# A change to a kernel

A Trainium2 kernel in raw Bass. Each change is traced through the code before it is run; then its result is given, and at the end why.

## The inputs

From the reference program:

~~~python
D_MODEL = 1024
BATCH = 1
SEQ = 512
DEPTH = 1
CHUNK = 64
N_HEADS_A = 4
HEAD_DIM_A = 64
WIDTH_A = N_HEADS_A * 2 * HEAD_DIM_A
Q_BLOCK = 128
N_HEADS_B = 8
HEAD_DIM_B = 64
WIDTH_B = N_HEADS_B * HEAD_DIM_B
N_PREV_CHUNKS = 8
REL_CLIP = 128
IN_COLS = 3 * WIDTH_A + 3 * WIDTH_B + 2 * D_MODEL
N_EXPERTS = 32
TOP_K = 4
D_FF = 1024
SWIGLU_ALPHA = 1.702
SWIGLU_LIMIT = 7.0
EXPERT_BLOCK = 128
DEEPNORM_ALPHA = (2 * DEPTH) ** 0.25
DEEPNORM_BETA = (8 * DEPTH) ** -0.25
LN_EPS = 1e-5
HEAD_DIM = D_MODEL // 16
NSA_HEADS = 6
NSA_KV_GROUPS = 2
NSA_HPG = NSA_HEADS // NSA_KV_GROUPS
CMP_BLOCK = 32
CMP_STRIDE = 16
CMP_HIDDEN = 2 * HEAD_DIM
SLC_BLOCK = 64
SLC_TOPN = 16
WINDOW = 512
NSA_QBLOCK = 64
FORCE_BONUS = 1000.0
NEG_BIG = -1e30
LB_FLOOR = 1e-30
SB_HEADS = 4
SB_QBLOCK = 128
HG_HEADS = 6
HG_KDIM = HEAD_DIM
HG_VDIM = HEAD_DIM
HG_CHUNK = 64
NUM_BUCKETS = 32
MAX_DISTANCE = 128
D_NSA = NSA_HEADS * HEAD_DIM
D_KV = NSA_KV_GROUPS * HEAD_DIM
D_SB = SB_HEADS * HEAD_DIM
def setup_inputs(seed=0):
    out = dict(first_inputs(seed))
    for name, value in second_inputs(seed + 1).items():
        if name != "x":
            out[name + "_2"] = value
    return out
def setup_inputs(seed=0):
    import zlib
    import numpy as np
    out = dict(_drawn_inputs(seed))
    spreads = {}
    factors = {'b_gate': 8.0,
     'lambda_q1': 24.477,
     'lambda_k1': 3.869,
     'lambda_q2': 4.906,
     'lambda_k2': 6.718,
     'subln_w': 5.452,
     'rel_bias': 8.0,
     'w_branch_b': 3.459,
     'b_router': 8.0,
     'b_exp_in': 8.0,
     'b_exp_out': 8.0,
     'cmp_pos_2': 8.0,
     'w_ck1_2': 5.547,
     'w_ck2_2': 5.529,
     'hg_norm_w_2': 5.943,
     'rel_bias_2': 5.089,
     'ln_b_2': 2.667}
    for name, (base, spread) in spreads.items():
        noise = np.random.default_rng([zlib.crc32(name.encode()), seed]).standard_normal(out[name].shape)
        drawn = base * np.exp(spread * noise) if base else spread * noise
        out[name] = jnp.asarray(drawn.astype(out[name].dtype))
    for name, factor in factors.items():
        out[name] = (out[name] * factor).astype(out[name].dtype)
    return out
~~~

## The kernel

This version passes the check below. Parts that the changes do not touch are left out, as marked.

~~~python
import concourse.bass as bass
from concourse import mybir
from contextlib import ExitStack
F32 = mybir.dt.float32
BF16 = mybir.dt.bfloat16
F32R = mybir.dt.float32r
I32 = mybir.dt.int32
U32 = mybir.dt.uint32
ALU = mybir.AluOpType
ACT = mybir.ActivationFunctionType
AX = mybir.AxisListType
ds = bass.ds
P = 128
D = 1024
S = 512
NT = S // P
NK = D // P
NEG = -1e30
# ... lines 19 to 22 left out
HD = 64
# ... lines 24 to 30 left out
C_ID, C_GT, C_LT, C_ONE, C_IOTA, C_DIST, C_P, C_END = 0, 128, 256, 384, 512, 640, 1152, 1160
Q2, KC2, VC2, KS2, VS2, KW2, VW2, G2, Z2 = 0, 384, 512, 640, 768, 896, 1024, 1152, 1170
SBQ, SBK, SBV, SBZ = 1554, 1810, 2066, 2322
HGQ, HGF, HGI, HGZ = 2578, 2962, 3346, 3730
NSA_J = 3
N_CMP = 31
BW = 896
def column_tiles(w, first, width=P):
# ... lines 39 to 41 left out
HG_UNITS, HG_W = 3, 384
def overlaid(nc, stack, name, shape):
    whole = stack.enter_context(nc.sbuf_tensor(name, shape, F32))
# ... lines 45 to 48 left out
class Stage:
# ... lines 50 to 56 left out
    def sb(self, name, shape, dt=F32):
        return self.stack.enter_context(self.nc.sbuf_tensor(f"{self.name}_{name}", shape, dt))
    def overlaid(self, name, shape):
        return overlaid(self.nc, self.stack, f"{self.name}_{name}", shape)
    def sem(self, name):
        if self.spent is None:
            return self.stack.enter_context(self.nc.semaphore(f"{self.name}_{name}"))
        self.spent.append(self.nc.alloc_semaphore(f"{self.name}_{name}"))
        return self.spent[-1]
# ... lines 66 to 73 left out
    def counted(self, **counts):
        for name, count in counts.items():
            self.done[name] += count
# ... lines 77 to 80 left out
    def __init__(self, hi, lo, whole=None):
        self.hi, self.lo, self.whole = hi, lo, whole
    def __getitem__(self, key):
        return Split(self.hi[key], self.lo[key])
def split_product(nc, out, lhs, rhs, start, stop):
    nc.tensor.matmul(out, lhs.hi, rhs.hi, start=start, stop=False)
    nc.tensor.matmul(out, lhs.hi, rhs.lo, start=False, stop=False)
    return nc.tensor.matmul(out, lhs.lo, rhs.hi, start=False, stop=stop)
def split_lower(engine, raw, upper, lower):
    return engine.tensor_tensor(lower, raw, upper.bitcast(F32), ALU.subtract)
NORM_SEMS = ("gain_in", "shift_in", "var_ready", "std_ready", "normed", "transposed", "copied", "hi_copied")
# ... lines 92 to 118 left out
        gain_in, shift_in, var_ready, std_ready, normed, transposed, copied, hi_copied = (k.norm[x] for x in NORM_SEMS)
# ... lines 120 to 189 left out
    k.norm.counted(var_ready=1)
# ... lines 191 to 211 left out
            load_ahead(sp, k, column_tiles(A["w_in"][0], 2 * WA, 512))
# ... lines 213 to 256 left out
        self.tiles, self.n = tiles, len(tiles)
# ... lines 258 to 262 left out
    b = dict(scores=st.sb("scores", [P, 4, S]), pt=st.sb("pt", [P, 3, S]), nm=st.sb("nm", [P, 4]),
             l=st.sb("l", [P, 4]), tiles_done=k.attention.done["scored"], out_done=k.attention.done["out_copied"])
    b.update((name, k.attention[name]) for name in ATTENTION_SEMS)
    return b
def attention_pe(nc, pe, k, items, b, u, between=()):
    N, between = items.n, list(between)
    per_step = -(-len(between) // (N + PV_LAG - BETWEEN_LAG))
    at = b["tiles_done"] + u * N
# ... lines 271 to 292 left out
            if it["first"] and (n == 0 or items.tiles[n - 1]["i"] != it["i"]):
# ... lines 294 to 301 left out
def attention_dve(nc, dve, k, items, b, u, copy_out):
    N = items.n
    at = b["tiles_done"] + u * N
# ... lines 305 to 322 left out
                nc.vector.scalar_tensor_tensor(out=e, in0=it["bias"](u), scalar=0.1 * NEG, in1=e,
                                               op0=ALU.is_gt, op1=ALU.mult)
# ... lines 325 to 334 left out
def attention_act(nc, act, k, items, b, u):
    N = items.n
    at = b["tiles_done"] + u * N
    for t in range(N + COPY_LAG):
        if t < N:
            s = b["scores"][:, t % 4, 0:items.tiles[t]["keys"]]
# ... lines 341 to 365 left out
UNIT_SEMS = ("w_in", "w_hi", "w_split", "projected", "evacuated", "v_hi", "v_lo", "v_ps", "v_sb", "zeroed")
def heads_stage(nc, name, k, units, load, projections, items, values, place, copy_out, keys=None):
    with Stage(nc, name) as st:
# ... lines 369 to 372 left out
        w_in, w_hi, w_split, projected, evacuated, v_hi, v_lo, v_ps, v_sb, zeroed = (k.units[x] for x in UNIT_SEMS)
# ... lines 374 to 398 left out
        def _(pe):
            def project(u, n, c):
                if c == 0:
                    pe.wait_ge(w_split, split0 + u * projections + n + 1)
                last = split_product(nc, k.bank[BANKS[n]][:, :], w[:, n, c, :], k.x_parts[:, c, :],
                                     c == 0, c == NK - 1)
                if c == NK - 1:
                    last.then_inc(projected, 1)
# ... lines 407 to 426 left out
        def _(act):
# ... lines 428 to 440 left out
            with act.Fori(0, units) as u:
                act.wait_ge(projected, projected0 + u * projections + projections)
                for m in range(2):
                    rows = slice(HD * m, HD * m + HD)
                    last = nc.scalar.activation(place["q"][m][rows, :], k.bank[BANKS[0]][rows, :], ACT.Copy,
                                                scale=HD ** -0.5)
# ... lines 447 to 451 left out
        def _(dve):
            if values is not None:
                for h in range(4):
                    dve.wait_ge(v_hi, v0 + h + 1)
                    part = slice(2 * h, 2 * h + 2)
# ... lines 457 to 471 left out
    k.attention.counted(scored=units * items.n, out_copied=units * NT)
    k.units.counted(w_in=16 * k.loads_per_unit * units, w_split=units * projections, projected=units * projections,
                    evacuated=2 * units, zeroed=1, v_hi=NT if values is not None else 0)
def first_attention_stage(nc, name, k, w, first_q, first_k, bias, shared_v, scale, out):
    with Stage(nc, name + "_heads") as st:
        q, kt = [st.sb(f"q{m}", [P, S]) for m in range(2)], st.sb("kt", [P, S])
        v = st.sb("v", [P, NT, 512])
        width = P if shared_v else HD
        tiles = []
        for i in range(NT):
            for m in range(2):
                col = 0 if shared_v else HD * m
                tiles.append(dict(
                    i=i, keys=(i + 1) * P, q=q[m][:, i * P:(i + 1) * P], kt=kt[:, 0:(i + 1) * P],
                    bias=lambda u, i=i, m=m: bias(u, m, (NT - 1 - i) * P, (i + 1) * P),
                    v=lambda u, j, col=col: v[:, ds(j, 1), ds(u * P + col, width)].rearrange("p o n -> p (o n)"),
                    out=(col, width), first=m == 0 or not shared_v, last=m == 1 or not shared_v, masked=False,
                    scale=lambda u, m=m: scale(m)))
# ... lines 490 to 495 left out
        heads_stage(nc, name, k, 4, load, 2, Items(tiles), v, dict(q=q), copy_out, keys=kt[:, :])
HEADS_SEMS = ("ready", "transposed", "sum_ready", "std_ready", "weight_in", "weight_ready", "tile_out")
def transpose_heads_stage(nc, name, k, o, o_t, heads=0, weight=None, eps=LN_EPS, factor=1.0, ahead=None):
    width = o.shape[2]
    tiles = width // P
    n, t0 = k.heads.done["ready"], k.heads.done["transposed"]
    with Stage(nc, name) as st:
        ready, transposed, sum_ready, std_ready, weight_in, weight_ready, tile_out = (
            k.heads[x] for x in HEADS_SEMS)
        parts = isinstance(o_t, Split)
# ... lines 506 to 564 left out
    k.heads.counted(transposed=tiles, ready=1 if heads else 0)
# ... lines 566 to 569 left out
def merge_stage(nc, k, A, oa_t, ob_t, m_t):
# ... lines 571 to 573 left out
    with Stage(nc, "merge") as st:
# ... lines 575 to 580 left out
        w_in = [st.sem("w0_in"), st.sem("w1_in")]
# ... lines 582 to 599 left out
        def _(pool):
            def split(p, f):
# ... lines 602 to 721 left out
    k.output.counted(w0_in=1)
# ... lines 723 to 729 left out
def route_stage(nc, k, A, r):
    with Stage(nc, "route", k.spent) as st:
# ... lines 732 to 744 left out
        before = st.sb("before", [P, MAX_BLOCKS, NE])
        slots, token, row, isnone = (st.sb(n, [P, MAX_BLOCKS]) for n in ("slots", "token", "row", "isnone"))
        token_i = st.sb("token_i", [P, MAX_BLOCKS], I32)
        w_in, logits_ps = st.sem("w_in"), st.sem("logits_ps")
        exped, chosen_ready, counted = (st.sem(n) for n in ("exped", "chosen_ready", "counted"))
# ... lines 750 to 758 left out
        def _(sp):
            sp.dma_start(wr[:, :, :], A["w_router"][0].rearrange("(k p) n -> p k n", p=P)).then_inc(w_in, 16)
            sp.dma_start(br[:, :], row_broadcast(A["b_router"][0])).then_inc(w_in, 16)
            for g in range(3):
                rows = full[32 * g:32 * g + 32, :]
# ... lines 764 to 904 left out
    k.split.counted(lo_ready=1)
def experts_stage(nc, k, A, r):
    with Stage(nc, "moe", k.spent) as st:
# ... lines 908 to 917 left out
        used, hi_ready, lo_ready = st.sem("used"), st.sem("hi_ready"), st.sem("lo_ready")
        x_ps, x_hi_ready, x_lo_ready, sel_ready = (st.sem(n) for n in ("x_ps", "x_hi_ready", "x_lo_ready", "sel_ready"))
        g_ready, sg_ready, a_ready = (st.sem(n) for n in ("g_ready", "sg_ready", "a_ready"))
# ... lines 921 to 925 left out
        def each_block(eng, body, before=None):
# ... lines 927 to 1026 left out
        def _(act):
# ... lines 1028 to 1039 left out
            def body(q, p, j):
                for h in range(HALVES):
# ... lines 1042 to 1054 left out
                    if h in (5, 9):
                        half = (5, 9).index(h)
# ... lines 1057 to 1064 left out
        def _(dve):
            def tokens_lo(j):
                for half in range(2):
                    part = slice(4 * half, 4 * half + 4)
# ... lines 1069 to 1089 left out
            def activations_lo(j, half):
                part = slice(4 * half, 4 * half + 4)
# ... lines 1092 to 1113 left out
def combine_stage(nc, k, r, x):
    with Stage(nc, "combine") as st:
        ys = [st.sb(f"ys{i}", [P, TOPK, D]) for i in range(NT - 1)]
        first_added = st.sem("first_added")
        y_in = [st.sem(f"y{i}_in") for i in range(NT)]
        rows = k.y_slots[0:SLOTS, :].rearrange("(i p c) n -> i p c n", p=P, c=TOPK)
        block = st.block()
        @block.sync
        def _(sp):
            for i in range(NT):
                if i == NT - 1:
                    sp.wait_ge(first_added, 1)
                for c in (0, 2):
                    sp.dma_start(ys[i % (NT - 1)][:, c:c + 2, :], rows[i][:, c:c + 2, :]).then_inc(y_in[i], 16)
# ... lines 1128 to 1142 left out
def nsa_keys_stage(nc, k, A, n, scratch):
    w2 = A["w_in_2"][0]
    NW = P + (Z2 - VW2)
    h0, l0, p0, w0, c0 = (k.split.done[x] for x in ("hi_ready", "lo_ready", "projected", "w_in", "copied"))
    with Stage(nc, "nsakv") as st:
# ... lines 1148 to 1161 left out
        w_in, pos_in, table_in = k.split["w_in"], st.sem("pos_in"), st.sem("table_in")
        c1_in = [st.sem("ck1_in"), st.sem("cv1_in")]
        hi_ready, lo_ready = k.split["hi_ready"], k.split["lo_ready"]
        projected, evacuated, blocks = k.split["projected"], k.split["copied"], st.sem("blocks")
        hid_ps, arg_ready, tanh_ready, hid_ready = (st.sem(x) for x in ("hid_ps", "arg_ready", "tanh_ready", "hid_ready"))
        cmp_ps, nat_ps = st.sem("cmp_ps"), st.sem("nat_ps")
        block = st.block()
        @block.sync
        def _(sp):
# ... lines 1171 to 1176 left out
            sp.wait_ge(projected, p0 + 3)
            for g in range(2):
                sp.dma_start(w1[1][HD * g:HD * g + HD, :, :],
                             A["w_cv1_2"][0].rearrange("(l d) h -> d l h", d=HD)).then_inc(c1_in[1], 16)
            sp.wait_ge(table_in, 16)
        @block.scalar
        def _(act):
# ... lines 1184 to 1187 left out
            for g in range(2):
                act.dma_start(w1[0][HD * g:HD * g + HD, :, :],
                              A["w_ck1_2"][0].rearrange("(l d) h -> d l h", d=HD)).then_inc(c1_in[0], 16)
# ... lines 1191 to 1193 left out
            for c in range(4):
                if c == 3:
                    act.wait_ge(w_in, w0 + 48)
                nc.scalar.copy(up[c][:, :, :], raws[c]).then_inc(hi_ready, 1)
            nc.scalar.copy(up_nat[:, :, :], wnat[:, :, :]).then_inc(hi_ready, 1)
            for c, dst in enumerate((src[0], src[1], n.ks_t, n.kw_t)):
                act.wait_ge(projected, p0 + c + 1)
                nc.scalar.copy(dst[:, :], k.bank[c][:, :]).then_inc(evacuated, 1)
# ... lines 1202 to 1208 left out
            nc.scalar.activation(th[:, :], t[:, :], ACT.Tanh, scale=0.7978845608028654).then_inc(tanh_ready, 1)
        @block.tensor
        def _(pe):
            for c in range(4):
                pe.wait_ge(lo_ready, l0 + c + 1)
                for f in range(NK):
                    last = split_product(nc, k.bank[c][:, :], w[c][:, f, :], k.x_parts[:, f, :], f == 0, f == NK - 1)
                last.then_inc(projected, 1)
            pe.wait_ge(lo_ready, l0 + 5)
# ... lines 1218 to 1222 left out
            pe.wait_ge(evacuated, c0 + 4)
            for c in range(2):
                pe.wait_ge(c1_in[c], (64, 32)[c])
                pe.wait_ge(blocks, c + 1)
                for g, bank in enumerate((2, 3)):
                    rows, cols = slice(HD * g, HD * g + HD), slice(c * N_CMP, (c + 1) * N_CMP)
                    for l in range(32):
                        last = nc.tensor.matmul(k.bank[bank][:, cols], w1[c][rows, l, :], blk[c][rows, l, :],
# ... lines 1231 to 1233 left out
            for g in range(2):
                nc.tensor.matmul(k.bank[0][HD * g:HD * g + HD, 0:N_CMP], wc2[0][:, :],
                                 act_h[:, g * N_CMP:(g + 1) * N_CMP], start=True, stop=True)
                last = nc.tensor.matmul(k.bank[1][0:N_CMP, HD * g:HD * g + HD],
# ... lines 1238 to 1241 left out
        def _(dve):
            for c in range(4):
                dve.wait_ge(hi_ready, h0 + c + 1)
                split_lower(nc.vector, raws[c], up[c][:, :, :], w[c].lo).then_inc(lo_ready, 1)
            dve.wait_ge(hi_ready, h0 + 5)
            split_lower(nc.vector, wnat[:, :, :], up_nat[:, :, :], w_nat.lo).then_inc(lo_ready, 1)
            dve.wait_ge(pos_in, 32)
            for c in range(2):
                dve.wait_ge(evacuated, c0 + c + 1)
                by_block = src[c][:, :].rearrange("p (n b) -> p b n", b=16)
                for a in range(2):
                    last = nc.vector.tensor_tensor(
                        blk[c][:, 16 * a:16 * a + 16, :], by_block[:, :, a:a + N_CMP],
                        pos[:, 16 * a:16 * a + 16].unsqueeze(2).to_broadcast([P, 16, N_CMP]), ALU.add)
                last.then_inc(blocks, 1)
            dve.wait_ge(hid_ps, 1)
            for g, bank in enumerate((2, 3)):
                nc.vector.tensor_copy(hid[:, :].rearrange("p (c g n) -> p c g n", c=2, g=2)[:, :, g, :],
                                      k.bank[bank][:, 0:2 * N_CMP].rearrange("p (c n) -> p c n", c=2))
            dve.drain()
            nc.vector.tensor_tensor(t[:, :], hid[:, :], hid[:, :], ALU.mult)
            dve.drain()
            nc.vector.tensor_scalar(t[:, :], t[:, :], 0.044715, 1.0, ALU.mult, ALU.add)
            dve.drain()
            nc.vector.tensor_tensor(t[:, :], t[:, :], hid[:, :], ALU.mult).then_inc(arg_ready, 1)
            dve.wait_ge(tanh_ready, 1)
            nc.vector.tensor_scalar(th[:, :], th[:, :], 1.0, 0.5, ALU.add, ALU.mult)
            dve.drain()
            nc.vector.tensor_tensor(act_h[:, :], th[:, :], hid[:, :], ALU.mult).then_inc(hid_ready, 1)
            dve.wait_ge(cmp_ps, 1)
            nc.vector.tensor_copy(n.kc_t[:, :], k.bank[0][:, 0:N_CMP])
            nc.vector.tensor_copy(n.vc[:, :], k.bank[1][0:N_CMP, 0:P])
    k.split.counted(hi_ready=5, lo_ready=5, projected=4, w_in=48, copied=4)
def nsa_attention_stage(nc, k, A, n, out):
    w2 = A["w_in_2"][0]
    with Stage(nc, "nsa_heads") as st:
        q = [st.sb(f"q{g}", [P, S]) for g in range(2)]
        tiles = []
        for i in range(NT):
            for g in range(2):
                for br in range(3):
                    keys = N_CMP if br == 0 else (i + 1) * P
                    kt = (n.kc_t, n.ks_t, n.kw_t)[br]
                    if br == 0:
                        first = BW - 481 - P * i
                        cols = slice(first, first + 16 * (N_CMP - 1) + 1, 16)
                    else:
                        cols = slice((NT - 1 - i) * P, S)
                    if br == 0:
                        def value(u, j, g=g):
                            return n.vc[0:N_CMP, HD * g:HD * g + HD]
                    else:
                        def value(u, j, g=g, v=(None, n.vs, n.vw)[br]):
                            return v[:, j, HD * g:HD * g + HD]
                    tiles.append(dict(
                        i=i, keys=keys, q=q[g][:, i * P:(i + 1) * P], kt=kt[:, 0:keys],
                        bias=lambda u, g=g, cols=cols: n.table[:, ds(u + 3 * g, 1), cols]
                            .rearrange("p o n -> p (o n)"),
                        v=value, out=(HD * g, HD), first=br == 0, last=br == 2, masked=br == 0 and i == 0,
                        scale=lambda u, i=i, c=9 * g + br: n.gates[:, i, ds(u * 3 + c, 1)]))
        out4 = out.rearrange("p i (g d) -> p i g d", g=2)
        def load(sp, u, raw):
            return [sp.dma_start(raw[:, 0, :, HD * g:HD * g + HD], column_tiles(w2, Q2 + 192 * g + u * HD, HD))
                    for g in range(2)]
        def copy_out(u, i):
            return nc.vector.tensor_copy(out4[:, i, :, ds(u * HD, HD)],
                                         k.bank[5 + i % 2][:, 0:P].rearrange("p (g d) -> p g d", g=2))
        k.loads_per_unit = 2
        heads_stage(nc, "nsa", k, NSA_J, load, 1, Items(tiles), None, dict(q=q), copy_out)
def negative_abs(nc, out, x, floor):
    return nc.vector.scalar_tensor_tensor(out=out, in0=floor, scalar=2.0, in1=x, op0=ALU.mult, op1=ALU.subtract)
# ... lines 1313 to 1336 stand in the diff
            sp.wait_ge(projected, p0 + 4)
# ... lines 1338 to 1470 stand in the diff
    with Stage(nc, "hgates") as st:
        raw_q, q_lower = st.overlaid("raw_q", [P, NK, HG_W])
        raws = [k.ahead[:, :, 0:HG_W], raw_q[:, :, :], k.ahead[:, :, 0:HG_W]]
        lowers = [k.ahead_lower[:, :, 0:HG_W], q_lower[:, :, :], k.ahead_lower[:, :, 0:HG_W]]
        up = [st.sb(f"up{x}", [P, NK, HG_W], F32R)[:, :, :] for x in "fq"]
        up.append(up[0])
        w = [Split(u, lower) for u, lower in zip(up, lowers)]
        ls, t1, t2 = h.qe, h.kd_t, h.kd
        zeros = st.sb("zeros", [P, P])
        q_in, v_in, hi_ready, lo_ready = k.split["w_in"], k.split["late_in"], k.split["hi_ready"], k.split["lo_ready"]
        arg_ready, act_done, kd_ps = (st.sem(x) for x in ("arg_ready", "act_done", "kd_ps"))
        projected, q_sb = k.split["projected"], k.split["copied"]
        edge_exp, kd_ready = st.sem("edge_exp"), st.sem("kd_ready")
        block = st.block()
        @block.sync
        def _(sp):
            sp.dma_start(raws[1], column_tiles(w2, HGQ, HG_W)).then_inc(q_in, 16)
            sp.wait_ge(projected, p0 + HG_UNITS)
            sp.dma_start(raws[2], column_tiles(w2, HGI, HG_W)).then_inc(v_in, 16)
        @block.tensor
        def _(pe):
            for n in range(2):
                pe.wait_ge(lo_ready, l0 + n + 1)
                for u in range(HG_UNITS):
                    for c in range(NK):
                        last = split_product(nc, k.bank[3 * n + u][:, :], w[n][:, c, u * P:(u + 1) * P],
                                             k.x_parts[:, c, :], c == 0, c == NK - 1)
                    last.then_inc(projected, 1)
            pe.wait_ge(lo_ready, l0 + 3)
            for i, bank in enumerate((6, 7, 3, 4)):
                if i == 2:
                    pe.wait_ge(q_sb, c0 + HG_UNITS)
                for c in range(NK):
                    last = split_product(nc, k.bank[bank][:, 0:HG_W], k.x_parts[:, c, i * P:(i + 1) * P],
                                         w[2][:, c, :], c == 0, c == NK - 1)
                last.then_inc(projected, 1)
            pe.wait_ge(kd_ready, 1)
            for u in range(HG_UNITS):
                for c in range(NT):
                    last = nc.tensor.transpose(k.bank[u][:, c * P:(c + 1) * P], h.kd[:, u, c * P:(c + 1) * P], k.ident)
                last.then_inc(kd_ps, 1)
        @block.scalar
        def _(act):
            for n, loaded in enumerate(((k.ahead_in, ahead_loads), (q_in, w0 + 16))):
                act.wait_ge(*loaded)
                nc.scalar.copy(up[n], raws[n]).then_inc(hi_ready, 1)
            act.wait_ge(arg_ready, 1)
            nc.scalar.activation(t1[:, :, :], t1[:, :, :], ACT.Exp)
            act.drain()
            nc.scalar.activation(t1[:, :, :], t1[:, :, :], ACT.Ln, bias=1.0).then_inc(act_done, 1)
            act.wait_ge(v_in, 16)
            nc.scalar.copy(up[2], raws[2]).then_inc(hi_ready, 1)
            for u in range(HG_UNITS):
                act.wait_ge(projected, p0 + HG_UNITS + u + 1)
                nc.scalar.copy(h.q[:, u, :], k.bank[3 + u][:, :]).then_inc(q_sb, 1)
            act.wait_ge(arg_ready, 2)
            nc.scalar.activation(t2[:, :, :], t2[:, :, :], ACT.Exp)
            nc.scalar.activation(h.key[:, :, :], h.key[:, :, :], ACT.Exp)
            act.drain()
            nc.scalar.activation(t2[:, :, :], t2[:, :, :], ACT.Ln, bias=1.0).then_inc(act_done, 1)
            for i, bank in enumerate((6, 7, 3, 4)):
                act.wait_ge(projected, p0 + 2 * HG_UNITS + i + 1)
                nc.scalar.copy(h.v[:, i, :], k.bank[bank][:, 0:HG_W])
            act.wait_ge(arg_ready, 3)
            nc.scalar.activation(h.kd[:, :, :], h.kd[:, :, :], ACT.Exp)
            nc.scalar.activation(h.eb[:, :, :], h.b[:, :, :], ACT.Exp).then_inc(edge_exp, 1)
            for u in range(HG_UNITS):
                act.wait_ge(kd_ps, u + 1)
                nc.scalar.copy(h.kd_t[:, u, :], k.bank[u][:, :])
        @block.vector
        def _(dve):
            nc.vector.memset(zeros[:, :], 0.0)
            def lower(n):
                dve.wait_ge(hi_ready, h0 + n + 1)
                split_lower(nc.vector, raws[n], up[n], w[n].lo).then_inc(lo_ready, 1)
            lower(0)
            lower(1)
            for u in range(HG_UNITS):
                dve.wait_ge(projected, p0 + u + 1)
                nc.vector.tensor_scalar(ls[:, u, :], k.bank[u][:, :], 0.0, None, ALU.min)
                dve.drain()
                negative_abs(nc, t1[:, u, :], k.bank[u][:, :], ls[:, u, :])
                nc.vector.tensor_tensor(h.key[:, u, :], ls[:, u, :], k.bank[u][:, :], ALU.subtract)
# ... lines 1554 to 1556 left out
            nc.vector.tensor_tensor(ls[:, :, :], ls[:, :, :], t1[:, :, :], ALU.subtract)
            nc.vector.tensor_tensor(h.key[:, :, :], h.key[:, :, :], t1[:, :, :], ALU.subtract)
            dve.drain()
            nc.vector.tensor_scalar(t1[:, :, :], ls[:, :, :], LOG_FLOOR, None, ALU.subtract)
# ... lines 1561 to 1579 left out
            dve.wait_ge(q_sb, c0 + HG_UNITS)
            nc.vector.tensor_tensor(h.qe[:, :, :], h.eb[:, :, :], h.q[:, :, :], ALU.mult)
    k.split.counted(hi_ready=3, lo_ready=3, projected=2 * HG_UNITS + NT, w_in=16, copied=HG_UNITS)
def hgrn_stage(nc, k, h, out):
    LEVELS = 8
    with Stage(nc, "hg") as st:
# ... lines 1586 to 1590 left out
        kd_t, qe, picked = st.sb("kd_t", [P, S]), st.sb("qe", [P, S]), st.sem("picked")
        diff_ready, lev_exp, lev_ready, lev_ps, lev_done = (st.sem(x) for x in (
            "diff_ready", "lev_exp", "lev_ready", "lev_ps", "lev_done"))
        grown, states_ready, o_ps, o_sb = (st.sem(x) for x in ("grown", "states_ready", "o_ps", "o_sb"))
        block = st.block()
        @block.gpsimd
        def _(pool):
            nc.gpsimd.memset(pool_carrier[:, :], 0.0)
            pool.drain()
            with pool.Fori(0, HG_UNITS) as u:
                pool.wait_ge(o_sb, u + 1)
# ... lines 1602 to 1606 left out
        def _(pe):
            with pe.Fori(0, HG_UNITS) as u:
                pe.wait_ge(o_sb, u + 1)
# ... lines 1610 to 1627 left out
                for c in range(NT):
                    chunk = slice(c * P, (c + 1) * P)
                    for m in range(2):
                        rows = slice(HD * m, HD * m + HD)
                        to = k.bank[5][:, c * P + HD * m:c * P + HD * m + HD]
# ... lines 1633 to 1636 left out
                last.then_inc(o_ps, 1)
        @block.scalar
        def _(act):
            with act.Fori(0, HG_UNITS) as u:
                for n in range(LEVELS - 1):
                    act.wait_ge(diff_ready, u * (LEVELS - 1) + n + 1)
                    nc.scalar.activation(lev[n % 2][:, :], lev[n % 2][:, :], ACT.Exp).then_inc(lev_exp, 1)
        @block.vector
        def _(dve):
# ... lines 1646 to 1651 left out
            dve.drain().then_inc(o_sb, 1)
            with dve.Fori(0, HG_UNITS) as u:
# ... lines 1654 to 1658 left out
                def exponents(n):
                    earlier, later = halves(unit(h.b), n)
# ... lines 1661 to 1667 left out
                def factors(n):
                    dve.wait_ge(lev_exp, u * (LEVELS - 1) + n + 1)
                    earlier, later = halves(lev[n % 2][:, :], n)
                    for m in range(2):
                        rows = slice(HD * m, HD * m + HD)
# ... lines 1673 to 1676 left out
                def itself():
                    dve.wait_ge(lev_ps, u * LEVELS + LEVELS - 2)
                    nc.vector.memset(carrier[:, :], 0.0)
                    for m in range(2):
                        rows = slice(HD * m, HD * m + HD)
# ... lines 1682 to 1695 left out
                for c in range(NT - 1):
                    for m in range(2):
                        rows = slice(HD * m, HD * m + HD)
# ... lines 1699 to 1722 left out
def silu_stage(nc, k, A, m_t):
    w2, ahead_loads = A["w_in_2"][0], k.ahead_loads
    FIRST = [Z2 + P * c for c in range(3)] + [SBZ + P * c for c in range(2)] + [HGZ + P * c for c in range(3)]
    h0, l0, p0, w0, c0 = (k.split.done[x] for x in ("hi_ready", "lo_ready", "projected", "w_in", "copied"))
    with Stage(nc, "silu") as st:
# ... lines 1728 to 1733 left out
        w_in = [k.split["w_in"], k.split["late_in"]]
        hi_ready, lo_ready = k.split["hi_ready"], k.split["lo_ready"]
        z_ps, sg_ready, gated = k.split["projected"], st.sem("sg_ready"), st.sem("gated")
# ... lines 1737 to 1784 left out
    k.split.counted(hi_ready=NK, lo_ready=NK, projected=NK, w_in=32, copied=0)
# ... lines 1786 to 1799 left out
def program(nc, A, out):
    k = Kernel()
    k.spent = []
    with ExitStack() as stack:
        def sb(name, shape, dt=F32):
            return stack.enter_context(nc.sbuf_tensor(name, shape, dt))
        k.bank = [stack.enter_context(nc.psum_tensor(f"bank{n}", [P, 512], F32)) for n in range(8)]
        k.const = sb("const", [P, C_END])
        k.hg_mask = sb("hg_mask", [P, 8 * P], I32)
        k.ident = k.const[:, C_ID:C_ID + P]
# ... lines 1810 to 1812 left out
        k.x_parts = Split(sb("x_hi", [P, NK, S], F32R)[:, :, :], sb("x_lo", [P, NK, S], F32R)[:, :, :])
        k.ahead, k.ahead_lower = overlaid(nc, stack, "ahead", [P, NK, 512])
# ... lines 1815 to 1822 left out
        k.row_stored, k.band_stored, k.t5_stored, k.mask_in, k.lam_ready = (
            stack.enter_context(nc.semaphore(n)) for n in ("row_stored", "band_stored", "t5_stored", "mask_in", "lam_ready"))
        k.band_table_in = stack.enter_context(nc.semaphore("band_table_in"))
        k.h1 = nc.dram_tensor("h1", (S, D), F32, kind="Internal").ap()
        k.y_slots = nc.dram_tensor("y_slots", (SLOTS + P, D), F32, kind="Internal").ap()
# ... lines 1828 to 1830 left out
        k.split = SharedSemaphores(nc, stack, "split", ("hi_ready", "lo_ready", "projected", "w_in", "late_in", "copied"))
# ... lines 1832 to 1834 left out
            load_merge(sp, A["w_in"][0], (A["w_branch_a"][0], A["w_branch_b"][0]), k.ahead_tiles, 0, k.ahead_in)
            k.ahead_loads += 64
        with ExitStack() as mixer:
            def msb(name, shape, dt=F32):
                return mixer.enter_context(nc.sbuf_tensor(name, shape, dt))
# ... lines 1840 to 1843 left out
                load_ahead(sp, k, column_tiles(A["w_in"][0], 5 * WA, 512))
                load_band_table(sp, k, band_table)
                spread_row(sp, k.z_t5, k.t5_row, k.t5_stored)
            with ExitStack() as s2:
                table = s2.enter_context(nc.sbuf_tensor("alibi_table", [P, 4, S], F32))
                oa = s2.enter_context(nc.sbuf_tensor("oa", [P, NT, WA], F32))
                setup_stage(nc, k, A, table)
                layer_norm_stage(nc, "ln0", k, k.x, x_t=k.x_parts, following=(A["ln1_g"][0], A["ln1_b"][0]),
                                 first=FirstNorm(nc, k, A, table))
# ... lines 1853 to 1856 left out
                transpose_heads_stage(nc, "diffnorm", k, oa[:, :, :], oa_t, 4,
                                      A["subln_w"].rearrange("o p -> p o"), LN_EPS, 1.0 - LAM_INIT,
                                      ahead=band_ahead)
# ... lines 1860 to 1872 left out
        with ExitStack() as moe:
            def rsb(name, shape, dt=F32):
                return moe.enter_context(nc.sbuf_tensor(name, shape, dt))
# ... lines 1876 to 1878 left out
            r.row, r.token = rsb("row", [P, MAX_BLOCKS], U32), rsb("token", [P, MAX_BLOCKS + 2], U32)
            r.bias = rsb("bias", [96, 3 * FF], BF16)
# ... lines 1881 to 1887 left out
        layer_norm_stage(nc, "ln2", k, k.x, x_t=k.x_parts,
                         ahead=column_tiles(w2, KC2, 3 * P), following=(A["ln_g_2"][0], A["ln_b_2"][0]))
        with ExitStack() as mixer:
            def msb(name, shape, dt=F32):
                return mixer.enter_context(nc.sbuf_tensor(name, shape, dt))
            m_t, m_lower = overlaid(nc, mixer, "mixed_t", [P, NK, S])
            with ExitStack() as s2:
                def nsb(name, shape, dt=F32):
                    return s2.enter_context(nc.sbuf_tensor(name, shape, dt))
# ... lines 1897 to 1904 left out
                transpose_heads_stage(nc, "nsat", k, o_nsa[:, :, :], m_t[:, 0:3, :],
                                      ahead=lambda sp: load_ahead(sp, k, column_tiles(w2, SBQ, 512)))
            stick_breaking_stage(nc, k, A, m_t[:, 3:5, :])
            with ExitStack() as s2:
                def hsb(name, shape):
                    return s2.enter_context(nc.sbuf_tensor(name, shape, F32))
# ... lines 1911 to 1917 left out
                transpose_heads_stage(nc, "hgt", k, o_hg[:, :, :], m_t[:, 5:8, :], 6,
                                      A["hg_norm_w_2"][0].rearrange("(c p) -> p c", p=P), RMS_EPS,
                                      ahead=lambda sp: load_ahead(sp, k, column_tiles(w2, Z2, HG_W)))
# ... lines 1921 to 1962 left out
~~~

## The check

Each version is built for the chip and then run in the instruction-level simulator with its race detector on. The run must end, and the outputs must be finite and agree with the reference within bounds. A version can fail by a data race, a semaphore race, a deadlock, NaN or inf, wrong values, a read of memory that it has not written, or a refusal by the build. The simulator fills memory that was never written with NaN and refuses most reads of bytes that still belong to an earlier tile.

## Change 1, to the kernel above

~~~diff
--- before.py
+++ after.py
@@ -1313,24 +1313,33 @@
 def stick_breaking_stage(nc, k, A, out_t):
     w2, ahead_loads = A["w_in_2"][0], k.ahead_loads
     HEADS, WIDTHS = 4, [S - P * j for j in range(NT)]
-    AT = [sum(WIDTHS[:j]) for j in range(NT)]
-    W = sum(WIDTHS)
+    AT, W = [0, 512, 1024, 896], 1280
+    PARTS = [slice(0, 512), slice(512, 1024), slice(1024, 1280)]
+    PROJECTIONS = (0, 2, 1, 3)
     h0, l0, p0, w0, c0 = (k.split.done[x] for x in ("hi_ready", "lo_ready", "projected", "w_in", "copied"))
     with Stage(nc, "sb") as st:
         up_qk, (raw_v, v_lower) = st.sb("up_qk", [P, NK, 512], F32R), st.overlaid("raw_v", [P, NK, 256])
         up_v = st.sb("up_v", [P, NK, 256], F32R)
         w_qk, w_v = Split(up_qk[:, :, :], k.ahead_lower[:, :, :]), Split(up_v[:, :, :], v_lower[:, :, :])
-        q, kt = st.sb("q", [P, HEADS, S]), st.sb("kt", [P, 2, S])
-        v = st.sb("v", [P, NT, 256])
-        ex, ls, rest = ([st.sb(f"{x}{p}", [P, W]) for p in range(2)] for x in ("ex", "ls", "rest"))
+        qk = st.sb("qk", [P, 4, S])
+        v, beyond = st.sb("v", [P, NT, 256]), st.sb("beyond", [P, P])
+        z, t = [st.sb(f"z{s}", [P, W]) for s in range(HEADS)], [st.sb(f"t{s}", [P, W]) for s in range(HEADS + 1)]
         w_in, hi_ready, lo_ready = k.split["w_in"], k.split["hi_ready"], k.split["lo_ready"]
-        projected, q_sb, v_sb = k.split["projected"], k.split["copied"], st.sem("v_sb")
-        z_ps, z_read, log_ready, rest_ready = (st.sem(x) for x in ("z_ps", "z_read", "log_ready", "rest_ready"))
-        between, sum_ready, a_exp, a_ready, o_ps, o_sb = (st.sem(x) for x in (
-            "between", "sum_ready", "a_exp", "a_ready", "o_ps", "o_sb"))
-        zeroed = st.sem("zeroed")
+        projected, qk_sb, v_sb = k.split["projected"], k.split["copied"], st.sem("v_sb")
+        z_ps, z_copied, z_abs, z_exp, log_ready = (st.sem(x) for x in ("z_ps", "z_copied", "z_abs", "z_exp", "log_ready"))
+        rest_ready, between, sum_ready, a_exp, o_ps = (st.sem(x) for x in (
+            "rest_ready", "between", "sum_ready", "a_exp", "o_ps"))
         below = k.const[:, C_LT:C_LT + P]
         block = st.block()
+        def parts(s):
+            first = 3 * (s % 2)
+            half = 256 * (s % 2)
+            return k.bank[first][:, :], k.bank[first + 1][:, :], k.bank[2][:, half:half + 256]
+        def place(s, j):
+            whole = parts(s)
+            return (whole[0], whole[1][:, 0:384], whole[2], whole[1][:, 384:512])[j]
+        def softplus_of(s):
+            return t[s - 1] if s else t[HEADS]
         @block.sync
         def _(sp):
             sp.dma_start(raw_v[:, :, :], column_tiles(w2, SBV, 256)).then_inc(w_in, 16)
@@ -1338,133 +1347,160 @@
             load_ahead(sp, k, column_tiles(w2, HGF, HG_W))
         @block.tensor
         def _(pe):
-            for n in range(4):
-                if n % 2 == 0:
-                    pe.wait_ge(lo_ready, l0 + n // 2 + 1)
+            def project(m, bank):
+                n = PROJECTIONS[m]
+                pe.wait_ge(lo_ready, l0 + m + 1)
                 for c in range(NK):
-                    last = split_product(nc, k.bank[n][:, :], w_qk[:, c, n * P:(n + 1) * P], k.x_parts[:, c, :],
+                    last = split_product(nc, k.bank[bank][:, :], w_qk[:, c, n * P:(n + 1) * P], k.x_parts[:, c, :],
                                          c == 0, c == NK - 1)
                 last.then_inc(projected, 1)
-            pe.wait_ge(lo_ready, l0 + 3)
-            for i in range(NT):
+            def scores(pair):
+                for j in range(NT):
+                    for s in (2 * pair, 2 * pair + 1):
+                        rows = slice(HD * (s % 2), HD * (s % 2) + HD)
+                        last = nc.tensor.matmul(place(s, j), qk[rows, 2 + pair, j * P:(j + 1) * P],
+                                                qk[rows, pair, j * P:S], start=True, stop=True)
+                last.then_inc(z_ps, 1)
+            def values(i, bank):
                 for c in range(NK):
-                    last = split_product(nc, k.bank[4 + i][:, 0:256], k.x_parts[:, c, i * P:(i + 1) * P],
-                                         w_v[:, c, :], c == 0, c == NK - 1)
-            last.then_inc(projected, 1)
-            def scores(s):
-                if s:
-                    pe.wait_ge(z_read, s)
+                    last = split_product(nc, k.bank[bank][:, 256 * (i % 2):256 * (i % 2) + 256],
+                                         k.x_parts[:, c, i * P:(i + 1) * P], w_v[:, c, :], c == 0, c == NK - 1)
+                if i % 2:
+                    last.then_inc(projected, 1)
+            def sum_between(s):
+                pe.wait_ge(rest_ready, s + 1)
                 for j in range(NT):
-                    last = nc.tensor.matmul(k.bank[j][:, 0:WIDTHS[j]], kt[:, s // 2, j * P:(j + 1) * P],
-                                            q[:, s, j * P:S], start=True, stop=True)
-                last.then_inc(z_ps, 1)
-            pe.wait_ge(zeroed, 1)
-            pe.wait_ge(q_sb, c0 + 4)
-            scores(0)
-            pe.wait_ge(v_sb, 1)
-            for s in range(HEADS):
-                if s + 1 < HEADS:
-                    scores(s + 1)
-                pe.wait_ge(rest_ready, s + 1)
-                if s:
-                    pe.wait_ge(o_sb, s)
-                for j in range(NT):
-                    for h in range(j, NT):
-                        later = C_GT if h == j else C_ONE
-                        last = nc.tensor.matmul(k.bank[4 + j][:, (h - j) * P:WIDTHS[j]],
-                                                k.const[:, later:later + P], rest[s % 2][:, AT[h]:AT[h] + WIDTHS[h]],
-                                                start=h == j, stop=h == NT - 1)
-                    last.then_inc(between, 1)
-                pe.wait_ge(a_ready, s + 1)
+                    to = place(s, j)
+                    nc.tensor.matmul(to[:, 0:P], k.ident, beyond[:, :], start=True, stop=False)
+                    if WIDTHS[j] > P:
+                        nc.tensor.matmul(to[:, P:WIDTHS[j]], k.const[:, C_GT:C_GT + P],
+                                         softplus_of(s)[:, AT[j] + P:AT[j] + WIDTHS[j]], start=True, stop=False)
+                    last = nc.tensor.matmul(to[:, 0:P], k.const[:, C_GT:C_GT + P],
+                                            softplus_of(s)[:, AT[j]:AT[j] + P], start=False, stop=True)
+                    for h in range(j + 1, NT):
+                        last = nc.tensor.matmul(to[:, (h - j) * P:WIDTHS[j]], k.const[:, C_ONE:C_ONE + P],
+                                                softplus_of(s)[:, AT[h]:AT[h] + WIDTHS[h]],
+                                                start=False, stop=h == NT - 1)
+                last.then_inc(between, 1)
+            def weigh(s):
+                pe.wait_ge(a_exp, s + 1)
                 rows, cols = slice(HD * (s % 2), HD * (s % 2) + HD), slice(HD * s, HD * s + HD)
                 for j in range(NT):
-                    last = nc.tensor.matmul(k.bank[4][rows, j * P:S], v[:, j, cols],
-                                            rest[s % 2][:, AT[j]:AT[j] + WIDTHS[j]], start=j == 0, stop=j == NT - 1)
+                    last = nc.tensor.matmul(k.bank[5 + s // 2][rows, j * P:S], v[:, j, cols],
+                                            z[s][:, AT[j]:AT[j] + WIDTHS[j]], start=j == 0, stop=j == NT - 1)
                 last.then_inc(o_ps, 1)
+            project(0, 5)
+            project(1, 6)
+            project(2, 7)
+            pe.wait_ge(qk_sb, c0 + 2)
+            scores(0)
+            project(3, 5)
+            pe.wait_ge(lo_ready, l0 + 5)
+            for i in range(2):
+                values(i, 6)
+            pe.wait_ge(qk_sb, c0 + 4)
+            pe.wait_ge(z_copied, 2)
+            scores(1)
+            for i in range(2, NT):
+                values(i, 7)
+            pe.wait_ge(z_copied, 4)
+            sum_between(0)
+            sum_between(1)
+            pe.wait_ge(v_sb, 2)
+            weigh(0)
+            pe.wait_ge(sum_ready, 1)
+            sum_between(2)
+            weigh(1)
+            pe.wait_ge(sum_ready, 2)
+            sum_between(3)
+            weigh(2)
+            weigh(3)
         @block.scalar
         def _(act):
+            def evacuate(m, bank):
+                n = PROJECTIONS[m]
+                act.wait_ge(projected, p0 + m + 1)
+                nc.scalar.activation(qk[:, n, :], k.bank[bank][:, :], ACT.Copy,
+                                     scale=HD ** -0.5 if n < 2 else 1.0).then_inc(qk_sb, 1)
+            def copy_scores(s):
+                act.wait_ge(z_ps, s // 2 + 1)
+                for part, bank in zip(PARTS, parts(s)):
+                    last = nc.scalar.copy(z[s][:, part], bank)
+                last.then_inc(z_copied, 1)
+            def exp(s):
+                act.wait_ge(z_abs, s + 1)
+                nc.scalar.activation(t[s][:, :], t[s][:, :], ACT.Exp, scale=-1.0).then_inc(z_exp, 1)
             act.wait_ge(k.ahead_in, ahead_loads)
-            for n in range(2):
-                nc.scalar.copy(up_qk[:, :, 256 * n:256 * n + 256], k.ahead[:, :, 256 * n:256 * n + 256])\
-                    .then_inc(hi_ready, 1)
+            for n in PROJECTIONS:
+                nc.scalar.copy(up_qk[:, :, n * P:(n + 1) * P], k.ahead[:, :, n * P:(n + 1) * P]).then_inc(hi_ready, 1)
             act.wait_ge(w_in, w0 + 16)
             nc.scalar.copy(up_v[:, :, :], raw_v[:, :, :]).then_inc(hi_ready, 1)
-            for n in range(2):
-                act.wait_ge(projected, p0 + n + 1)
-                for m in range(2):
-                    rows = slice(HD * m, HD * m + HD)
-                    last = nc.scalar.activation(q[rows, 2 * n + m, :], k.bank[n][rows, :], ACT.Copy, scale=HD ** -0.5)
-                last.then_inc(q_sb, 1)
-            for n in range(2):
-                act.wait_ge(projected, p0 + n + 3)
-                nc.scalar.copy(kt[:, n, :], k.bank[2 + n][:, :]).then_inc(q_sb, 1)
+            evacuate(0, 5)
+            evacuate(1, 6)
+            evacuate(2, 7)
+            copy_scores(0)
+            copy_scores(1)
+            evacuate(3, 5)
+            exp(0)
+            exp(1)
             act.wait_ge(projected, p0 + 5)
-            for i in range(NT):
-                last = nc.scalar.copy(v[:, i, :], k.bank[4 + i][:, 0:256])
-            last.then_inc(v_sb, 1)
-            def logs(s):
-                act.wait_ge(z_read, s + 1)
-                nc.scalar.activation(ex[s % 2][:, :], ex[s % 2][:, :], ACT.Exp)
-                act.drain()
-                nc.scalar.activation(ex[s % 2][:, :], ex[s % 2][:, :], ACT.Ln, bias=1.0).then_inc(log_ready, 1)
-            logs(0)
+            nc.scalar.copy(v[:, 0:2, :].rearrange("p i n -> p (i n)"), k.bank[6][:, :]).then_inc(v_sb, 1)
+            copy_scores(2)
+            copy_scores(3)
+            exp(2)
+            exp(3)
+            act.wait_ge(projected, p0 + 6)
+            nc.scalar.copy(v[:, 2:4, :].rearrange("p i n -> p (i n)"), k.bank[7][:, :]).then_inc(v_sb, 1)
             for s in range(HEADS):
-                if s + 1 < HEADS:
-                    logs(s + 1)
+                act.wait_ge(z_exp, s + 1)
+                nc.scalar.activation(t[s][:, :], t[s][:, :], ACT.Ln, bias=1.0).then_inc(log_ready, 1)
+            for s in range(HEADS):
                 act.wait_ge(sum_ready, s + 1)
-                nc.scalar.activation(rest[s % 2][:, :], rest[s % 2][:, :], ACT.Exp).then_inc(a_exp, 1)
+                nc.scalar.activation(z[s][:, :], z[s][:, :], ACT.Exp).then_inc(a_exp, 1)
         @block.vector
         def _(dve):
-            for n in range(2):
-                part = slice(256 * n, 256 * n + 256)
-                dve.wait_ge(hi_ready, h0 + n + 1)
+            for m, n in enumerate(PROJECTIONS):
+                part = slice(n * P, (n + 1) * P)
+                dve.wait_ge(hi_ready, h0 + m + 1)
                 split_lower(nc.vector, k.ahead[:, :, part], up_qk[:, :, part], w_qk.lo[:, :, part]).then_inc(lo_ready, 1)
-            dve.wait_ge(hi_ready, h0 + 3)
+            dve.wait_ge(hi_ready, h0 + 5)
             split_lower(nc.vector, raw_v[:, :, :], up_v[:, :, :], w_v.lo).then_inc(lo_ready, 1)
-            for s in range(HEADS):
-                m = s % 2
-                nc.vector.memset(q[HD - HD * m:P - HD * m, s, :], 0.0)
-            dve.drain().then_inc(zeroed, 1)
-            def below_zero(s):
-                dve.wait_ge(z_ps, s + 1)
-                for j in range(NT):
-                    nc.vector.tensor_scalar(ls[s % 2][:, AT[j]:AT[j] + WIDTHS[j]], k.bank[j][:, 0:WIDTHS[j]], 0.0,
-                                            None, ALU.min)
+            nc.vector.tensor_scalar(beyond[:, :], below, NEG, -NEG, ALU.mult, ALU.add)
+            def magnitudes(s):
+                dve.wait_ge(z_copied, s + 1)
+                nc.vector.scalar_tensor_tensor(out=t[s][:, :], in0=z[s][:, :], scalar=-1.0, in1=z[s][:, :],
+                                               op0=ALU.mult, op1=ALU.max).then_inc(z_abs, 1)
+            def softplus(s):
+                dve.wait_ge(log_ready, s + 1)
+                sp = softplus_of(s)
+                nc.vector.scalar_tensor_tensor(out=sp[:, :], in0=z[s][:, :], scalar=0.0, in1=t[s][:, :],
+                                               op0=ALU.max, op1=ALU.add)
+                nc.vector.scalar_tensor_tensor(out=z[s][:, :], in0=z[s][:, :], scalar=0.0, in1=t[s][:, :],
+                                               op0=ALU.min, op1=ALU.subtract)
                 dve.drain()
                 for j in range(NT):
-                    at = slice(AT[j], AT[j] + WIDTHS[j])
-                    negative_abs(nc, ex[s % 2][:, at], k.bank[j][:, 0:WIDTHS[j]], ls[s % 2][:, at])
-                    nc.vector.tensor_tensor(rest[s % 2][:, at], ls[s % 2][:, at], k.bank[j][:, 0:WIDTHS[j]],
-                                            ALU.subtract)
-                dve.drain().then_inc(z_read, 1)
-            below_zero(0)
+                    diag = sp[:, AT[j]:AT[j] + P]
+                    last = nc.vector.tensor_tensor(diag, diag, below, ALU.mult)
+                last.then_inc(rest_ready, 1)
+            def arguments(s):
+                dve.wait_ge(between, s + 1)
+                for part, bank in zip(PARTS, parts(s)):
+                    last = nc.vector.tensor_tensor(z[s][:, part], z[s][:, part], bank, ALU.subtract)
+                last.then_inc(sum_ready, 1)
             for s in range(HEADS):
-                p = s % 2
-                dve.wait_ge(log_ready, s + 1)
-                nc.vector.tensor_tensor(rest[p][:, :], rest[p][:, :], ex[p][:, :], ALU.subtract)
-                nc.vector.tensor_tensor(ls[p][:, :], ls[p][:, :], ex[p][:, :], ALU.subtract)
-                dve.drain()
-                for j in range(NT):
-                    diag = rest[p][:, AT[j]:AT[j] + P]
-                    nc.vector.tensor_tensor(diag, diag, below, ALU.mult)
-                dve.drain().then_inc(rest_ready, 1)
-                if s + 1 < HEADS:
-                    below_zero(s + 1)
-                for j in range(NT):
-                    at = slice(AT[j], AT[j] + WIDTHS[j])
-                    dve.wait_ge(between, s * 4 + NT)
-                    nc.vector.tensor_tensor(rest[p][:, at], ls[p][:, at], k.bank[4 + j][:, 0:WIDTHS[j]], ALU.add)
-                dve.drain().then_inc(sum_ready, 1)
-                dve.wait_ge(a_exp, s + 1)
-                for j in range(NT):
-                    diag = rest[p][:, AT[j]:AT[j] + P]
-                    nc.vector.tensor_tensor(diag, diag, below, ALU.mult)
-                dve.drain().then_inc(a_ready, 1)
-                dve.wait_ge(o_ps, s + 1)
-                rows = slice(HD * p, HD * p + HD)
-                nc.vector.tensor_copy(out_t[rows, s // 2, :], k.bank[4][rows, :])
-                dve.drain().then_inc(o_sb, 1)
-    k.split.counted(hi_ready=3, lo_ready=3, projected=5, w_in=16, copied=4)
+                magnitudes(s)
+            softplus(0)
+            softplus(1)
+            arguments(0)
+            softplus(2)
+            arguments(1)
+            softplus(3)
+            arguments(2)
+            arguments(3)
+            for pair in range(2):
+                dve.wait_ge(o_ps, 2 * pair + 2)
+                nc.vector.tensor_copy(out_t[:, pair, :], k.bank[5 + pair][:, :])
+    k.split.counted(hi_ready=5, lo_ready=5, projected=6, w_in=16, copied=4)
 def hgrn_gates_stage(nc, k, A, h):
     w2, ahead_loads = A["w_in_2"][0], k.ahead_loads
     h0, l0, p0, w0, c0 = (k.split.done[x] for x in ("hi_ready", "lo_ready", "projected", "w_in", "copied"))
~~~

### Trace

1. The diff, in order.
   - Layout: `AT, W = [0, 512, 1024, 896], 1280`, `PARTS` and `PROJECTIONS = (0, 2, 1, 3)` replace the cumulative offsets.
   - Buffers: `qk`, `beyond`, `z[0..3]`, `t[0..4]` replace `q`, `kt`, `ex`, `ls`, `rest`.
   - Semaphores: `z_copied`, `z_abs`, `z_exp` are new; `z_read`, `a_ready`, `o_sb`, `zeroed` go.
   - `parts`, `place`, `softplus_of`: even heads use banks 0, 1 and 2[0:256]; odd heads use 3, 4 and 2[256:512].
   - PE: four projections in banks 5, 6, 7, 5; scores by pair; values in 6 and 7; `sum_between` with a mask matmul; `weigh` into 5 and 6.
   - ACT: five upper copies, evacuations, score copies, Exp, Ln, Exp.
   - DVE: five lower splits, `beyond`, magnitudes, softplus, arguments, two output copies.
   - `counted`: hi 5, lo 5, projected 6, copied 4.

2. Does the new layout agree between SBUF and PSUM? Widths are 512, 384, 256, 128. Block 1 occupies 512:896, block 3 occupies 896:1024 and block 2 occupies 1024:1280. `place` gives `whole[1][:, 0:384]` to block 1 and `whole[1][:, 384:512]` to block 3, and `PARTS[1]` is 512:1024. Block 2 is `PARTS[2]`, 256 wide. The three parts therefore map exactly. This closes.

3. Projections. `PROJECTIONS[1]` is 2, so after `pe.wait_ge(qk_sb, c0 + 2)` both `qk[:, 0]` and `qk[:, 2]` are present, which are the operands `qk[rows, 2 + pair]` and `qk[rows, pair]` for pair 0. Pair 1 reads 1 and 3 after `c0 + 4`. ACT waits `p0 + m + 1` for m = 0..3, then `p0 + 5` and `p0 + 6`. PE increments `projected` four times, then at i = 1 and i = 3: six in all. Upper copies and lower splits are five each. The counted totals agree.

4. Bank reuse on 5, 6 and 7. `project(3, 5)` follows `qk_sb c0 + 2`, so bank 5 has been evacuated. `values(0..1, 6)` needs evacuation 1, also covered. `values(2..3, 7)` needs evacuation 2, covered by `c0 + 4`. `weigh(0)` writes bank 5 after `c0 + 4`, and `weigh(2)` writes bank 6 after `v_sb` 2. These close. The `k.ahead` reload waits `p0 + 4`, after all readers of its columns and of the overlaid lower part.

5. Can the engines wait in a circle? PE scores(0) needs two evacuations. ACT does those and evacuation 2, then copies heads 0 and 1, giving `z_copied` 2; `project(3, 5)` gives evacuation 3. PE then issues scores(1). ACT's `exp(0)` needs `z_abs` 1, which DVE's magnitudes(0) gives after `z_copied` 1. Copies 2 and 3 bring `z_copied` to 4, then exp(2) and exp(3), Ln four times, softplus(0) and (1), sum_between(0) and (1), arguments(0), Exp(0), weigh(0). `sum_between(2)` needs `sum_ready` 1 and `rest_ready` 3; DVE runs arguments(0) and softplus(2) before needing `between` 2. `sum_between(3)` needs `sum_ready` 2 and `rest_ready` 4, given by arguments(1) and softplus(3). No cycle.

6. Rotation of `t`. softplus(0) writes `t[4]` from `t[0]`; softplus(1) writes `t[0]`, already read by softplus(0) before its `dve.drain()`; softplus(2) writes `t[1]`; softplus(3) writes `t[2]`. PE reads `t[4]`, `t[0]`, `t[1]`, `t[2]` for heads 0..3, so no later write hits a tile PE reads. The second in-place write to `z[s]` is drained before the diagonals, and `arguments` comes later. `beyond` is written once by DVE before the drains that precede `rest_ready` 1. This closes.

7. Bank 2 is shared by two heads. `sum_between(1)` writes 2[256:512] with no wait on `sum_ready` 1, while `arguments(0)` reads 2[0:256] after `between` 1. Likewise `sum_between(2)` may write 2[0:256] while `arguments(1)` reads the other half. The Trainium skill's PSUM page says a TensorE write and a VectorE access to one bank and quadrant collide even on disjoint columns. In time, `sum_between` reaches block 2 only after ten matmuls for blocks 0 and 1 (six and four), while DVE reads three parts. Bytes never overlap. A conflict is possible, and no semaphore excludes it.

8. scores: at j = 2, heads 0 and 1 use rows 0:64 and 64:128 and both write bank 2. These are different row tiles writing one bank, which the same page warns of. The columns are disjoint and the queue order is PE's own. It is a second possible conflict on the chip; whether the check reports it is not shown by the code.

9. What does `sum_between` accumulate? Take s = 0, j = 0, with `to` = bank 0.
   - `nc.tensor.matmul(to[:, 0:P], k.ident, beyond[:, :], start=True, stop=False)` clears the bank's bits, writes the mask into columns 0:128 and sets their bits.
   - The matmul into `to[:, P:WIDTHS[j]]`, columns 128:512, also has `start=True`.
   - The matmul into `to[:, 0:P]` then has `start=False`.

   Does the second start leave the bits of columns 0:128 alone? The Trainium skill's PSUM page says `first_mm` clears the written-bits over the whole 2 KiB bank on every quadrant written, whichever columns it writes. So the bits of 0:128 are clear when the third matmul arrives, and it overwrites. The mask is lost. Later `C_ONE` matmuls use columns from 128 on, whose bits are set, and they accumulate correctly.

10. Other blocks. j = 1 (bank 1, 0:384) and j = 2 (bank 2, 256 wide) have `WIDTHS[j] > P`, so the same loss occurs. For j = 3 the middle matmul is skipped and the mask survives. Its start clears bank 1's bits, but block 1's group has finished and its data stays. The same holds for all four heads.

11. Does another line mask the diagonal? `beyond` is `below * NEG - NEG`: 0 where `below` is 1 and 1e30 where it is 0. The old multiplication by `below` after the last Exp is gone; the remaining one applies only to the softplus. `arguments` subtracts the bank from the log-sigmoid. With the mask lost, a forbidden entry gets exp(log-sigmoid minus a finite sum), a positive weight, instead of exp(-1e30) = 0. `weigh` multiplies all of `z[s][:, AT[j]:AT[j] + WIDTHS[j]]` by `v`, including these entries. Up to 128 forbidden keys enter each query of blocks 0 to 2. The arguments remain nonpositive (each is a log-sigmoid minus sums of nonnegative softplus), so the result is finite.

12. Operands: `arguments` has one PSUM input, the magnitude and softplus operations have SBUF inputs at one start partition, and all matmul outputs lie within one bank. SBUF grows from 47104 to 58880 bytes per partition for the changed tiles (8192 + 4096 + 512 + 20480 + 25600); the total cannot be formed from the printed lines.

13. The loss of the mask is certain on every schedule, because PE order alone decides it. The bank-2 conflicts are possible. The forecast is a run that ends with finite but wrong outputs; a reported bank-2 conflict is the main alternative.

Verdict before the run: it gives wrong values (chance of passing: 12 in 100).

### Result

The version failed with a data race.

~~~text
PsumBankConflict: PSUM bank conflict (core 0): PE WRITE(bank2) and the earlier PE WRITE(bank2) both use PSUM bank 2, partitions 0-31, and nothing orders them: the earlier instruction is PE instruction #8148 and engine PE is only synchronized with PE instructions through #8119. PSUM collision: two Tensor Engine matmuls from different row tiles (stationary operands at SBUF partitions 0 and 64, tiling mode 64x128) write the same PSUM bank quadrant (partitions 0-127 and 0-127) without ordering. The PE array runs different row tiles of one tiling mode concurrently; on trn2 this is NRT error 1004 (PSUM_COLLISION) at 4 or more fp32 columns per matmul and silently wrong sums at 1-2 columns.
Prior Instruction I-6797 :  PE Matmult out=[dt.float32@bank2_set:[[512, 128], [1, 256]]] in=[dt.float32@sb_qk_set+256:[[2048, 64], [1, 256]], dt.float32@sb_qk_set+1280:[[2048, 64], [1, 128]]] start_tensor_calc=True stop_tensor_calc=True tile_size=(64, 128) tile_position=(0, 0) 
Current Instruction I-6798 :  PE Matmult out=[dt.float32@bank2_set+256:[[512, 128], [1, 256]]] in=[dt.float32@sb_qk_set+131328:[[2048, 64], [1, 256]], dt.float32@sb_qk_set+132352:[[2048, 64], [1, 128]]] start_tensor_calc=True stop_tensor_calc=True tile_size=(64, 128) tile_position=(64, 0) 
~~~

## Trying a fix

Step 8 found it: I-6797 and I-6798 are `scores(0)` at j = 2, stationary partitions 0 and 64, both in bank 2, unordered. A PE wait must separate them; moving banks would displace banks 5 to 7. Steps 7 and 9 name two further faults, mended too.

~~~diff
--- before.py
+++ after.py
@@ -1330,4 +1330,5 @@
         rest_ready, between, sum_ready, a_exp, o_ps = (st.sem(x) for x in (
             "rest_ready", "between", "sum_ready", "a_exp", "o_ps"))
+        even_ps = st.sem("even_ps")
         below = k.const[:, C_LT:C_LT + P]
         block = st.block()
@@ -1361,4 +1362,7 @@
                         last = nc.tensor.matmul(place(s, j), qk[rows, 2 + pair, j * P:(j + 1) * P],
                                                 qk[rows, pair, j * P:S], start=True, stop=True)
+                        if j == 2 and s % 2 == 0:
+                            last.then_inc(even_ps, 1)
+                            pe.wait_ge(even_ps, pair + 1)
                 last.then_inc(z_ps, 1)
             def values(i, bank):
@@ -1371,11 +1375,10 @@
                 pe.wait_ge(rest_ready, s + 1)
                 for j in range(NT):
+                    if j == 2 and s:
+                        pe.wait_ge(sum_ready, s)
                     to = place(s, j)
-                    nc.tensor.matmul(to[:, 0:P], k.ident, beyond[:, :], start=True, stop=False)
-                    if WIDTHS[j] > P:
-                        nc.tensor.matmul(to[:, P:WIDTHS[j]], k.const[:, C_GT:C_GT + P],
-                                         softplus_of(s)[:, AT[j] + P:AT[j] + WIDTHS[j]], start=True, stop=False)
-                    last = nc.tensor.matmul(to[:, 0:P], k.const[:, C_GT:C_GT + P],
-                                            softplus_of(s)[:, AT[j]:AT[j] + P], start=False, stop=True)
+                    nc.tensor.matmul(to[:, 0:WIDTHS[j]], k.const[:, C_GT:C_GT + P],
+                                     softplus_of(s)[:, AT[j]:AT[j] + WIDTHS[j]], start=True, stop=False)
+                    last = nc.tensor.matmul(to[:, 0:P], k.ident, beyond[:, :], start=False, stop=j == NT - 1)
                     for h in range(j + 1, NT):
                         last = nc.tensor.matmul(to[:, (h - j) * P:WIDTHS[j]], k.const[:, C_ONE:C_ONE + P],
~~~

The PE wait orders the row tiles in both pairs. Waiting for `sum_ready` s before block 2 keeps PE off bank 2 while `arguments(s - 1)` reads it, and DVE never needs that later sum first, so no cycle forms. One start per block keeps the mask. The new semaphore brings the stage to twelve, as before the change. A fault in left-out lines, or numerical disagreement, remains the main risk. Chance of passing: 85 in 100.

The patched version passed the check.

The run confirms a version with all three mends, which was not run on a chip; no run tested the mask change or the `sum_ready` wait alone. The row-tile fault is cured, but PE gives up overlap at `j` = 2 and behind `arguments(s - 1)`; block 3 waits too, though its bank needs no such wait. "A PE wait must separate them" is too strong: separate banks would do as well.

## Why change 1 failed

The rule is the PSUM page's: row tiles run concurrently, and two of them must not write one bank and quadrant at once, even in disjoint columns. The old kernel had no row tiles here: `kt[:, s // 2, ...]` contracted all 128 partitions, with `q` zeroed in the other half.

A chip would be harmed: the page reports error 1004 at four or more fp32 columns per matmul, and these write 256.

The trace in hindsight. Step 8 found the pair but left it open with "The columns are disjoint and the queue order is PE's own". The PSUM page gives bank and quadrant as the unit and requires software to order row tiles. Step 13 then called the conflict merely possible and ranked it below the mask, although `rows` and `half` show an unordered pair on every schedule and `scores(0)` comes before any `sum_between`.

The mask loss of steps 9 to 11 follows from the zero region but was not run in isolation. The patched version lacks it: one full-width `start=True` matmul comes first, then `k.ident` with `start=False`.

Step 7's overlap of PE and DVE on bank 2 is a possible conflict, also not run in isolation; the patched version excludes it with a wait on `sum_ready`. The step's count is wrong: blocks 0 and 1 take six and five matmuls, eleven in all.

To carry over. When a change makes matmuls contract over different partition ranges, and so use different row tiles, list the PSUM banks and quadrants that each row tile writes. Two row tiles of one tiling mode with nothing ordering them must not share one, whatever their columns.
